# A change to a kernel

A Trainium2 kernel in raw Bass. Each change is traced through the code before it is run; then its result is given, and at the end why.

## The inputs

From the reference program:

~~~python
D_MODEL = 1024
BATCH = 1
SEQ = 1024
DEPTH = 1
DEC_BATCH = 8
DEC_SEQ = 1
PAST_LEN = 1024
PAGE_SIZE = 128
GROUPS = ((128, 1), (512, 4), (2048, 16))
N_GROUPS = 3
HD_A = 64
H_G = D_MODEL // 256
A_QKV = N_GROUPS * 3 * H_G * HD_A
A_OUT = H_G * HD_A
Q_BLOCK = 128
ATTN_SCALE = HD_A ** -0.5
N_BUCKETS = 32
REL_MAX_DIST = 2048
HB = D_MODEL // 128
DK = 128
DV = 128
B_QK = HB * DK
B_V = HB * DV
CONV_W = 4
CONV_DIM = 2 * B_QK + B_V
CHUNK = 64
N_IN = A_QKV + CONV_DIM + B_V + 2 * HB + 2 * D_MODEL
SPLIT_IDX = [A_QKV, A_QKV + CONV_DIM, A_QKV + CONV_DIM + B_V, A_QKV + CONV_DIM + B_V + HB,
             A_QKV + CONV_DIM + B_V + 2 * HB, A_QKV + CONV_DIM + B_V + 2 * HB + D_MODEL]
D_FF = -(-8 * D_MODEL // (3 * 256)) * 256
EPS = 1e-6
kernel_name = "hybrid_dilated_attn_gated_deltanet_decode_step"
_drawn_inputs = setup_inputs
def setup_inputs(seed: int = 0) -> dict:
    key = jax.random.key(seed)
    ks = jax.random.split(key, 22)
    f32 = jnp.float32
    nrm = lambda k, shape: jax.random.normal(k, shape, f32)
    lens = [min(w, PAST_LEN) for (w, _) in GROUPS]
    dt = jnp.exp(jax.random.uniform(ks[12], (DEPTH, HB), f32, math.log(1e-3), math.log(1e-1)))
    return {
        'x_prompt': nrm(ks[0], (BATCH, SEQ, D_MODEL)),
        'x_sample': nrm(ks[1], (DEC_BATCH, DEC_SEQ, D_MODEL)),
        'cache_kv_w128': nrm(ks[2], (DEPTH, DEC_BATCH, lens[0], 2, H_G, HD_A)),
        'cache_kv_w512': nrm(ks[3], (DEPTH, DEC_BATCH, lens[1], 2, H_G, HD_A)),
        'cache_kv_w2048': nrm(ks[4], (DEPTH, DEC_BATCH, lens[2], 2, H_G, HD_A)),
        'state_delta': 0.1 * nrm(ks[5], (DEPTH, DEC_BATCH, HB, DK, DV)),
        'state_conv': nrm(ks[6], (DEPTH, DEC_BATCH, CONV_W - 1, CONV_DIM)),
        'rel_bias': 0.5 * nrm(ks[7], (N_BUCKETS, N_GROUPS * H_G)),
        'norm_pre_mix': 1.0 + 0.02 * nrm(ks[8], (DEPTH, D_MODEL)),
        'w_in': nrm(ks[9], (DEPTH, D_MODEL, N_IN)) * D_MODEL ** -0.5,
        'conv_w': nrm(ks[10], (DEPTH, CONV_W, CONV_DIM)) * CONV_W ** -0.5,
        'a_log': jnp.log(jax.random.uniform(ks[11], (DEPTH, HB), f32, 1.0, 16.0)),
        'dt_bias': dt + jnp.log(-jnp.expm1(-dt)),
        'norm_delta': 1.0 + 0.02 * nrm(ks[13], (DEPTH, DV)),
        'w_branch_a': nrm(ks[14], (DEPTH, A_OUT, D_MODEL)) * A_OUT ** -0.5,
        'w_branch_b': nrm(ks[15], (DEPTH, B_V, D_MODEL)) * B_V ** -0.5,
        'w_out': nrm(ks[16], (DEPTH, D_MODEL, D_MODEL)) * D_MODEL ** -0.5,
        'norm_post_mix': 1.0 + 0.02 * nrm(ks[17], (DEPTH, D_MODEL)),
        'norm_pre_ffn': 1.0 + 0.02 * nrm(ks[18], (DEPTH, D_MODEL)),
        'w_ffn_in': nrm(ks[19], (DEPTH, D_MODEL, 2 * D_FF)) * D_MODEL ** -0.5,
        'w_ffn_out': nrm(ks[20], (DEPTH, D_FF, D_MODEL)) * D_FF ** -0.5,
        'norm_post_ffn': 1.0 + 0.02 * nrm(ks[21], (DEPTH, D_MODEL)),
    }
def setup_inputs(seed=0):
    import zlib
    import numpy as np
    out = dict(_drawn_inputs(seed))
    spreads = {}
    factors = {'norm_delta': 3.446, 'norm_post_mix': 3.485, 'norm_pre_ffn': 3.508, 'norm_post_ffn': 4.752}
    for name, (base, spread) in spreads.items():
        noise = np.random.default_rng([zlib.crc32(name.encode()), seed]).standard_normal(out[name].shape)
        drawn = base * np.exp(spread * noise) if base else spread * noise
        out[name] = __import__('jax').numpy.asarray(drawn.astype(out[name].dtype))
    for name, factor in factors.items():
        out[name] = (out[name] * factor).astype(out[name].dtype)
    return out
~~~

## The kernel

This version passes the check below. Parts that the changes do not touch are left out, as marked.

~~~python
import math
from contextlib import ExitStack
import concourse.bass as bass
from concourse import mybir
FP = mybir.dt.float32
FR = mybir.dt.float32r
ACT = mybir.ActivationFunctionType
ALU = mybir.AluOpType
AX = mybir.AxisListType
P = 128
D = 1024
L = 1024
NS = 8
NT = L // P
T = L + NS
KT = D // P
NG, HA, HD = 3, 4, 64
HB, DK = 8, 128
LEVELS = 3
# ... lines 20 to 30 left out
CS = 28
class Event:
    def __init__(self, sem, per=1, skip=0):
        self.sem, self.per, self.skip = sem, per, skip
    def at(self, turn, step=1):
# ... lines 36 to 40 left out
    def upto(self, n):
        while self.need is not None and self.need <= n:
            self.need = next(self.steps, None)
# ... lines 44 to 49 left out
def build(nc, a, o):
    ctx = ExitStack()
    with ctx:
        n_names = [0]
        def sb(stack, name, shape, dt=FP):
            return stack.enter_context(nc.sbuf_tensor(name, shape, dt))
        def right(stack, name, shape, dt=FP):
            return stack.enter_context(nc.sbuf_tensor(name, shape, dt, side="right"))
        def pb(stack, name):
            return stack.enter_context(nc.psum_tensor(name, [P, 512], FP))
        live = []
        def sem(name):
            n_names[0] += 1
            live.append(nc.alloc_semaphore(name=f"{name}_{n_names[0]}"))
            return live[-1]
        def pool_sem(name):
            n_names[0] += 1
            return nc.alloc_semaphore(name=f"{name}_{n_names[0]}")
# ... lines 68 to 83 left out
        ident = sb(early, "ident", [P, P])
        norm_dv = sb(early, "norm_dv", [P, 1])
        conv_new = sb(early, "conv_new", [P, 24, 3 + NS])
        ident_ones = sb(early, "ones", [P, P])
        banks = [pb(ctx, f"bank{i}") for i in range(8)]
# ... lines 89 to 117 left out
            def load(sp, i, j, n, t):
                sp.wait_ge(made[j].sem, made[j].at(i, 0))
                sp.dma_start(rows[j][:n], row_tile(t)).then_inc(loaded[j].sem, 16)
# ... lines 121 to 217 left out
        oa_s = sb(oa_stack, "oa_s", [P, 2, NS]); qT_s = sb(oa_stack, "qT_s", [P, NG, 2, NS])
# ... lines 219 to 227 left out
        def beta_decay_steps(s):
# ... lines 229 to 237 left out
            ld, sp_hi, sp_lo, pj, evac, tr, tk = (sem(n) for n in ("ld", "shi", "slo", "pj", "ev", "tr", "tk"))
            dv, ac, mm = sem("dve_step"), sem("act_step"), sem("mm")
            def load(sp):
                with nc.allow_non_contiguous_dma(reason="16 columns"):
                    sp.dma_start(raw[:], w_in[:, :, BA0:BA0 + 16]).then_inc(ld, 16)
                sp.dma_start(par[:, 0], a["a_log"][0].partition_broadcast(P)).then_inc(ld, 16)
                sp.dma_start(par[:, 1], a["dt_bias"][0].partition_broadcast(P)).then_inc(ld, 16)
                sp.dma_start(tri[:], a["c_sums"].rearrange("n p f -> p n f")).then_inc(ld, 16)
# ... lines 246 to 292 left out
            def dve_second(v):
                v.wait_ge(dv, 1)
                v.wait_ge(tr, 1)
                src = banks[3][:, :16 * NT].rearrange("p (i c) -> p c i", c=16)
# ... lines 297 to 322 left out
                part = [banks[4][:, 64 * i:64 * i + 64].rearrange("p (h c) -> p h c", h=HB) for i in range(2)]
# ... lines 324 to 331 left out
            def over(eng):
# ... lines 333 to 339 left out
        kvs_scr = dram("kvs_scr", (NS, NG, 2, HA * HD))
# ... lines 341 to 348 left out
        def dram_rows(g, t, x):
            if g == 0:
                return x[t * P:(t + 1) * P]
            if g == 1:
# ... lines 353 to 362 stand in the diff
                act.dma_start(table[32:33], a["c_ones"][0:1, :NG * HA]).then_inc(ld, 16)
                act.dma_start(onehot[:], a["c_onehot"]).then_inc(ld, 16)
            def store(sp):
                sp.wait_ge(cp, NG * HA)
                sp.dma_start(bias_scr.rearrange("n p x -> p n x"), res[:]).then_inc(out, 16)
                sp.wait_ge(out, 16)
            def products(pe, n):
                if n == 0:
                    pe.wait_ge(spread, 1)
# ... lines 372 to 375 left out
            def widen(v):
                v.wait_ge(ld, 48)
                nc.vector.tensor_copy(wide[:], table[:].unsqueeze(2).to_broadcast([33, NG * HA, P])).then_inc(spread, 1)
            def copies(v, n):
                v.wait_ge(mm, n + 1)
                nc.vector.tensor_copy(res[:, n], banks[4 + n % 4][:, :3 * P]).then_inc(cp, 1)
            def over(eng, stored):
                eng.wait_ge(cp, NG * HA)
# ... lines 384 to 390 stand in the diff
                    kv_hi = right(weights, "a_kv_hi", [P, KT, KV], FR); q_hi = right(weights, "a_q_hi", [P, KT, Q], FR)
# ... lines 392 to 403 stand in the diff
                tile_done = [ev("tile_done", 3, 1) for j in range(2)]
# ... lines 405 to 421 stand in the diff
                pT = sb(s, "a_pT", [P, HA * 2 * P])
                os_ = sb(s, "a_os", [P, 2, HA * HS]); nm = sb(s, "a_nm", [P, 2, HA])
                N = dict(kv_hi=1, kv_lo=1, q_hi=1, q_lo=1, kvd=9, kv_ev=9, ktd=8, kt_ev=8, qd=6, q_ev=6, qs=1,
                         sd=8, st=16, mx=8, nm=8, ex=8, ptd=8, pt_ev=8, pv=8, oe=8)
# ... lines 426 to 428 left out
                kvo = [sem("a_kvo") for _ in range(NG)]
                oso = [sem("a_oso") for _ in range(2)]
                KVO = (3, 6, 10)
# ... lines 432 to 450 left out
                def wt(eng, name, g, k):
                    if E[name].at(g, k) > 0:
                        eng.wait_ge(E[name].sem, E[name].at(g, k))
# ... lines 454 to 515 left out
                def _(sp):
                    def load(g, part):
                        c0 = g * 3 * HA * HD
                        if part == "kv":
                            wt(sp, "kvd", g, 0)
                            sp.dma_start(kv_raw[:], w_in[:, :, c0 + Q:c0 + Q + KV]).then_inc(kv_ld, 16)
                        else:
                            wt(sp, "qd", g, 0)
                            sp.dma_start(q_raw[:], w_in[:, :, c0:c0 + Q]).then_inc(q_ld, 16)
                    bias_store(sp)
                    beta_over(sp)
                    for g in range(NG):
# ... lines 528 to 532 left out
                        for t in range(NT + 1):
# ... lines 534 to 538 left out
                            elif g == 2:
                                wt(sp, "kv_ev", g, t + 1)
                                sp.dma_start(dram_rows(2, t, out), kv[:, t]).then_inc(kvo[g], 16)
                            elif (g == 0 and t == NT - 1):
                                wt(sp, "kv_ev", g, t + 1)
                                sp.dma_start(out, kv[:, t]).then_inc(kvo[g], 16)
                            elif g == 1 and t % 2:
                                wt(sp, "kv_ev", g, t + 1)
                                sp.dma_start(out[t // 2::4], kv[:, t]).then_inc(kvo[g], 16)
                        if g + 1 < NG:
                            load(g + 1, "kv"); load(g + 1, "q")
# ... lines 550 to 563 stand in the diff
                                         os_[:, t % 2]).then_inc(oso[t % 2], 16)
                    for j in range(2):
                        sp.wait_ge(oso[j], NG * NT // 2 * 16)
                    for g in range(NG):
                        sp.wait_ge(kvo[g], KVO[g] * 16)
                @block.tensor
                def _(pe):
# ... lines 571 to 577 left out
                    def kv_steps(g):
                        for t in range(NT + 1):
                            n = P if t < NT else NS
                            sel = key_rows(g, t) if t < NT else (lambda x: x[:, L:])
# ... lines 582 to 594 left out
                    def scores(g, t):
                        wt(pe, "st", g, 2 * t - 2 if g == AHEAD and t else 2 * t)
                        ks = blocks(g, t)
                        sel = key_rows(g, t)
# ... lines 599 to 741 left out
                def _(v):
                    def out_copy(g, t):
                        wt(v, "pv", g, t + 1)
                        for e in range(2):
                            src = banks[4][:].rearrange("p (m e w) -> p m e w", m=2, e=2)[:, :, e, 64 * e:64 * e + 64]
# ... lines 747 to 766 left out
                    def tile(g, t, fill):
# ... lines 768 to 771 left out
                        for e in range(2):
                            src = banks[e][:].rearrange("p (h k) -> p h k", h=2)[:, :, ks]
                            if g == AHEAD:
                                src = banks[5 * (t % 2) + e][:, :256].rearrange("p (m k) -> p m k", m=2)
# ... lines 776 to 799 left out
                    v.wait_ge(kv_half, 1)
                    split_lo(v, kv_lo[:, :4], kv_raw[:, :4], kv_hi[:, :4])
# ... lines 802 to 808 stand in the diff
            def step(self, ins, mark=None):
                self.n += 1
# ... lines 811 to 816 left out
        def pair_block(name, turns, nk_a, rhs_a, rhs_b, w_a, w_b, gates, out_scr, prelude, used, last_y, after):
            next_weights, next_rows, next_w0_hi, next_w0_lo, next_hi, next_lo = after
            nk = nk_a + KT
            with ExitStack() as s, nc.Block() as block:
# ... lines 821 to 829 left out
                group = [sem("p_group") for _ in range(2)]; tile_done = [sem("p_tile") for _ in range(2)]
# ... lines 831 to 1191 left out
        def last_rows(src_scr, weight, norm_w, resid, resid_s, out, out_s, w_raw, st_raw, st0):
            KC, CHUNKS, SLOTS = FT // 2, 2, 4
# ... lines 1194 to 1239 left out
                        def rows(n):
                            sp.wait_ge(lo_d[n % 2], n // 2)
                            load_rows(sp, n)
# ... lines 1243 to 1472 left out
            def rows(sp):
                for j in range(2):
                    sp.dma_start(st_raw[j][:, :KT - 1], src[:, :KT - 1, j * P:(j + 1) * P]).then_inc(st_ld[j], 16)
# ... lines 1476 to 1490 left out
        def row_block(name, src_scr, nk, chunks, weight, norm_w, resid, out, next_norm, w_raw, w0, st_raw, st_hi, st_lo,
# ... lines 1492 to 1496 left out
            with ExitStack() as s, nc.Block() as block:
# ... lines 1498 to 1551 left out
                    def load(sp, q, i, j, n):
                        sp.wait_ge(lo_d[j], 1 + use(q, i, j))
                        if isinstance(i, int) and i == 1 and j == 0:
                            sp.wait_ge(*y_stored)
                        if not (isinstance(i, int) and i == 0):
                            sp.dma_start(st_raw[j][:, :, :n], src[:, q * kc:(q + 1) * kc, bass.ds((2 * i + j) * P, n)]
                                         ).then_inc(st_ld[j], 16)
                        if q == chunks - 1:
                            sp.wait_ge(normed[j], 1 + 2 * i)
                            sp.dma_start(xr[j][:n], resid(2 * i + j)).then_inc(xld[j], 16)
# ... lines 1562 to 1626 left out
                def _(act):
# ... lines 1628 to 1677 left out
                    def turn_in(act, i, j, n):
# ... lines 1679 to 1681 left out
                        for half in range(2):
                            src = banks[4 + 2 * j + half][:].rearrange("p (k c) -> p k c", k=4)[:, :, :n]
# ... lines 1684 to 1697 left out
                def _(v):
# ... lines 1699 to 1740 left out
                    def turn_in(v, i, j, n):
                        if next_norm is None:
                            return
                        for half in range(2):
                            v.wait_ge(next_hi[j], 2 * i + half + 1)
                            src = banks[4 + 2 * j + half][:].rearrange("p (k c) -> p k c", k=4)[:, :, :n]
# ... lines 1747 to 1749 left out
                    def split_weights(v, q):
                        for n in range(pieces):
                            m = q * pieces + n
                            if m == 0:
                                continue
                            v.wait_ge(w_hid, m + 1)
                            split_lo(v, w_lo[m][:], w_raw[m % slots][:, 0], w_hi[m][:]).then_inc(w_lod, 1)
# ... lines 1757 to 1778 stand in the diff
                    last = nc.tensor.transpose(banks[3 + k // 12][:, (k % 12) * CS:(k % 12 + 1) * CS],
                                               rows[:, k * P:(k + 1) * P], ident[:CS, :CS])
                last.then_inc(tr, 1)
            def take(v):
                nc.vector.memset(eps_col[:], EPS).then_inc(ev_, 1)
                for m in range(3):
                    nc.vector.memset(pre[m][:, 0:3], 0.0)
                v.wait_ge(tr, 1)
                for b in range(2):
                    src = banks[3 + b][:, :12 * CS].rearrange("p (k c) -> p k c", c=CS)
                    nc.vector.tensor_copy(conv_state[:, 12 * b:12 * b + 12], src[:, :, :24])
                    last = nc.vector.tensor_scalar(conv_wt[:, 12 * b:12 * b + 12], src[:, :, 24:], 0.5, None,
                                                   ALU.mult)
                last.then_inc(ev_, 1)
# ... lines 1793 to 1823 stand in the diff
                def rows(g, part):
# ... lines 1825 to 1835 stand in the diff
                        sp.dma_start(scr[:], self_[:]).then_inc(moved, 16)
                        sp.wait_ge(moved, 16)
                        for b in range(NS):
                            sp.dma_start(self_r[HA * b:HA * b + HA], scr[b].rearrange("g h -> h g")).then_inc(moved, 16)
                else:
                    for g in range(NG):
                        sp.dma_start(v_c[:NKEY[g], g], rows(g, 1)).then_inc(v_ld, 16)
# ... lines 1843 to 1855 left out
            def spread_q(pe, g):
# ... lines 1857 to 1860 left out
                for b in range(NS):
                    dst = q_banks[b // 2][:, 256 * (b % 2):256 * (b % 2) + 256]
                    nc.tensor.matmul(dst, sel[:, b:b + 1].to_broadcast([NS, P]), q_lo[:, g], start=True, stop=False)
                    last = nc.tensor.matmul(dst, sel[:, b:b + 1].to_broadcast([NS, P]), q_hi[:, g], start=False, stop=True)
                last.then_inc(ten, 1)
            def turn_scores(pe):
# ... lines 1867 to 1873 stand in the diff
                for g in range(NG):
                    k = NKEY[g]
                    last = nc.tensor.transpose(banks[7][:k, g * R:(g + 1) * R], S[:, g, :k], ident[:R, :R])
                last.then_inc(ten, 1)
                made(pe, "diag")
                nc.tensor.matmul(banks[5][:NS, :NG * R], of_row[:], pdiag[:].rearrange("p g r -> p (g r)"),
                                 start=True, stop=True).then_inc(ten, 1)
# ... lines 1881 to 1904 stand in the diff
                                                 .to_broadcast([33, NS, HA]))
                last.then_inc(vec, 1)
                nc.vector.tensor_copy(sel[:], ident[:NS, :NS]).then_inc(vec, 1)
                turned(v, "q_turned")
                nc.vector.memset(S[:], 0.0)
                nc.vector.tensor_copy(q_row[:, 0:2].rearrange("p g c -> p (g c)"), banks[6][:NS, :])
                nc.vector.tensor_copy(q_row[:, 2], banks[7][:NS, :256]).then_inc(vec, 1)
                made(v, "q_rows")
                nc.vector.tensor_copy(q_hi[:], q_row[:]).then_inc(vec, 1)
                made(v, "q_split", -1)
                split_lo(v, q_lo[:], q_row[:], q_hi[:]).then_inc(vec, 1)
                nc.vector.tensor_tensor(own[:, :, 0], q_row[:], own[:, :, 0], ALU.mult).then_inc(vec, 1)
                made(v, "own_products")
# ... lines 1918 to 1933 stand in the diff
                turned(v, "biased")
                v.wait_ge(moved, 16 * 9)
                nc.vector.tensor_copy(of_row[:], banks[5][:R, 400:400 + NS])
# ... lines 1937 to 1940 left out
                last.then_inc(vec, 1)
# ... lines 1942 to 1947 left out
            def probabilities(v):
                v.wait_ge(exped, 2)
                nc.vector.reciprocal(st[:, 3:4], st[:, 2:3]).then_inc(vec, 1)
                made(v, "inverse")
                nc.vector.tensor_scalar(S[:], S[:], st[:, 3:4], None, ALU.mult).then_inc(vec, 1)
                made(v, "probs")
                nc.vector.tensor_copy(pself_r[:], S[:, :, P]).then_inc(vec, 1)
                made(v, "own_probs")
                nc.vector.tensor_tensor(pdiag[:], ident[:R, :R].unsqueeze(1).to_broadcast([R, NG, R]),
# ... lines 1957 to 1976 stand in the diff
        def merge_steps(s, vec, exped, f):
            def made(eng, n):
                eng.wait_ge(vec, VECTOR["merge"] + n)
# ... lines 1980 to 1982 left out
            def load(sp):
                for g in range(NG):
                    sp.dma_start(stats[:, g].rearrange("p t n h -> p t (n h)"),
                                 att_scr[g].rearrange("(t p) w -> p t w", p=P)[:, :, DEN:]).then_inc(st_ld, 16)
                sp.dma_start(merged[:], att_scr[0].rearrange("(t p) w -> p t w", p=P)[:, :, :DEN]).then_inc(rows_ld, 16)
# ... lines 1988 to 1990 left out
            def weights(v):
# ... lines 1992 to 2014 left out
            def rows(pool, t, x):
                def weight(g):
                    return f[:, g, t].unsqueeze(2).to_broadcast([P, HA, HD])
                y = merged[:, t].rearrange("p (h d) -> p h d", h=HA)
                of = [x[:, g].rearrange("p (h d) -> p h d", h=HA) for g in range(2)]
                pool.dma_start(x, att_scr[1:, t * P:(t + 1) * P, :DEN].rearrange("g p c -> p g c")).then_inc(x_ld, 16)
                if t == 0:
                    made(pool, 8)
                    pool.wait_ge(rows_ld, 16)
                nc.gpsimd.tensor_tensor(y, y, weight(0), ALU.mult)
                pool.wait_ge(x_ld, 16 * t + 16)
                nc.gpsimd.tensor_tensor(of[0], of[0], weight(1), ALU.mult)
                nc.gpsimd.tensor_tensor(of[1], of[1], weight(2), ALU.mult).then_inc(row, 1)
                pool.wait_ge(row, 3 * t + 1)
                nc.gpsimd.tensor_tensor(y, y, of[0], ALU.add).then_inc(row, 1)
                pool.wait_ge(row, 3 * t + 2)
                nc.gpsimd.tensor_tensor(y, y, of[1], ALU.add).then_inc(row, 1)
# ... lines 2032 to 2044 stand in the diff
            with ExitStack() as place:
# ... lines 2046 to 2061 stand in the diff
            t_sb = [sb(s, f"t_sb{b}", [P, 4, P]) for b in range(2)]
            u_sb = [sb(s, f"u_sb{b}", [P, 4, P]) for b in range(2)]
            x_sb = [w_t[:, 4 * b:4 * b + 4] for b in range(2)]
            u_val = sb(s, "u_val", F8)
            qe = u_val[:].rearrange("p a b -> p (a b)")
            vnew = [sb(s, f"vnew{j}", [P, P]) for j in range(2)]
            state = [sb(s, f"state{j}", [P, P]) for j in range(2)]
            gate = [sb(s, f"gate{m}", [P, T]) for m in range(2)]
            base = sb(s, "base", [NB * NT, SUB * SUB]); prod = sb(s, "base_prod", [NB * NT, SUB * SUB // 4])
            ub = sb(s, "ub", F8)
# ... lines 2072 to 2078 left out
            conv_rows = [x[:3 + NS, :D] for x in (*gate, tanh)]
# ... lines 2080 to 2098 left out
            GATES, CONVS = "ab", "qkv"
            STEPS = 3 * KT
# ... lines 2101 to 2117 left out
                return {0: "a", 1: "q", 2: "k", 3: "v", 4: "b", 5: "z"}
            def begun_before(h, m):
                return h == 0 and m < FIRST
# ... lines 2121 to 2127 stand in the diff
                kind = turn_tiles(h)
                return kind, min(kind), max(kind) + 1, not is_last(h)
            def wait(eng, event, turn, step):
                if not (isinstance(turn, int) and event.at(turn, step) <= 0):
                    eng.wait_ge(event.sem, event.at(turn, step))
            def inc(ins, name):
                ins.then_inc(E[name].sem, 1)
            def wt(eng, name, i, k):
                wait(eng, E[name], i, k)
# ... lines 2137 to 2165 left out
            def project_act(act, h, prev):
# ... lines 2167 to 2172 left out
                def read_out(m, g):
# ... lines 2174 to 2186 left out
                    src = banks[g][:, :G3]
# ... lines 2188 to 2198 left out
                def tanh_of(n):
                    wait(act, conv, h, 7 * n + 7)
                    wait(act, silu, h, n)
                    nc.scalar.activation(tanh[:], qkv[n][:], ACT.Tanh).then_inc(thalf.sem, 1)
# ... lines 2203 to 2211 left out
                for m in range(first, end + 1):
                    n, x, before = m * STEPS, kind.get(m, "end"), kind.get(m - 1, "none")
# ... lines 2214 to 2217 left out
                    if before in GATES:
                        yield n + KT + 1
                        gate_out(GATES.index(before))
# ... lines 2221 to 2227 stand in the diff
                        yield n + 3 * KT
                        read_out(m, 2)
                    if m + 2 < end and (h or m + 2 > FIRST + 1):
# ... lines 2231 to 2246 left out
            def project_dve(v, h, prev):
# ... lines 2248 to 2266 left out
                for m in range(first, end + 1):
                    n, x, before = m * STEPS, kind.get(m, "end"), kind.get(m - 1, "none")
                    if before in CONVS:
# ... lines 2270 to 2277 left out
                        st = conv_state[:, k8].rearrange("p o (b j) -> p (o b) j", j=3)
# ... lines 2279 to 2701 left out
            with nc.Block() as block:
                @block.sync
                def _(sp):
                    def load(h, prev, recur=False):
                        for m, kind in turn_tiles(h).items():
                            if prev is None and m <= FIRST:
                                continue
                            if m == 3 and recur:
                                base_to(sp, prev)
                            if m == 5 and recur:
                                base_from(sp, prev)
                            j, u = m % 2, m // 2
# ... lines 2714 to 2725 stand in the diff
                    load(HB, HB - 1)
                    def ob_load(h):
                        if h < 3:
                            wait(sp, conv, HB, 0); wt(sp, "cn", HB, 0)
                        elif h < 5:
                            wait(sp, wlo[0], HB, 1); wait(sp, wlo[1], HB, 1)
# ... lines 2732 to 2764 left out
                        pool.dma_start(o["delta_s"][0, :, h].rearrange("b k v -> k b v"), S0[:]).then_inc(s_out, 16)
                    pool.wait_ge(s_out, 16 * HB)
                @block.tensor
# ... lines 2768 to 2774 stand in the diff
                            fill.upto(PE_SPREAD[g])
                            if g == 0:
                                constants_over(pe)
# ... lines 2778 to 2859 left out
        with ExitStack() as s:
# ... lines 2861 to 2863 left out
            w_raw = [right(s, f"o_wr{j}", [P, D]) for j in range(4)]
# ... lines 2865 to 2876 left out
def shape_constants():
# ... lines 2878 to 2883 left out
    mask = np.stack([np.where(j > i, far, -far), np.where(j >= i, far, -far)])
    levels = np.stack([(i // (2 * s) == j // (2 * s)) & ((i // s) % 2 == 1) & ((j // s) % 2 == 0)
                       for s in (16, 32, 64)])
    onehot = np.zeros((33, NG, 3 * P), f)
    onehot_s = np.zeros((33, NG, P + 1), f)
    onehot[32], onehot_s[32] = -far, -far
# ... lines 2890 to 2893 left out
        step, last = (2, HD - 1) if g == 2 else (1, P)
# ... lines 2895 to 2901 left out
        onehot_s[bucket[0], g, P] = 1
        onehot_s[32, g, P] = 0
# ... lines 2904 to 2930 left out
~~~

## The check

Each version is built for the chip and then run in the instruction-level simulator with its race detector on. The run must end, and the outputs must be finite and agree with the reference within bounds. A version can fail by a data race, a semaphore race, a deadlock, NaN or inf, wrong values, a read of memory that it has not written, or a refusal by the build. The simulator fills memory that was never written with NaN and refuses most reads of bytes that still belong to an earlier tile. The race detector takes semaphore waits and drains, with what follows from them, as order. Queue order serves between TensorE's matmuls and transposes, except in the row-tile case below; on another engine it does not order a compute instruction's write after an earlier compute instruction's read, whatever the distance. It also counts as data races, when nothing orders them, two engines on one PSUM bank and 32-partition quadrant, reads included; two matmuls from different row tiles of one tiling mode into one bank and quadrant; and two Pool instructions in which different Q7 cores both read or both write the same 16 partitions, the cores being counted from each operand's start partition. A wait on an engine's compute instruction covers its earlier compute instructions. Most reads of SBUF or PSUM bytes last written under another tensor's name are refused, padding included.

## Change 1, to the kernel above

~~~diff
--- before.py
+++ after.py
@@ -353,10 +353,9 @@
                 c, n = t // 2, t % 2
                 return x[c + 4 * P * n:c + 4 * P * n + 4 * P - 3:4]
             return x[t::NT]
-        def bias_steps(s):
+        def bias_steps(s, res):
             table = sb(s, "bias_table", [33, NG * HA]); onehot = sb(s, "onehot", [33, NG, 3 * P])
             wide = sb(s, "bias_wide", [33, NG * HA, P])
-            res = sb(s, "bias_res", [P, NG * HA, 3 * P])
             ld, spread, mm, cp, out = sem("b_ld"), sem("b_spread"), sem("b_mm"), sem("b_cp"), sem("b_out")
             def load(act):
                 act.dma_start(table[:32], a["rel_bias"]).then_inc(ld, 16)
@@ -384,7 +383,7 @@
                 if stored:
                     eng.wait_ge(out, 16)
             return load, store, products, widen, copies, over, (ld, spread, mm)
-        def attention_block(used, begun, hd, hd_keys):
+        def attention_block(used, begun, hd, hd_keys, hd_rest):
             with ExitStack() as s:
                 KV, Q = 2 * HA * HD, HA * HD
                 with ExitStack() as weights:
@@ -392,12 +391,22 @@
                     with ExitStack() as place:
                         kv_raw = right(place, "a_kv_raw", [P, KT, KV]); q_raw = right(place, "a_q_raw", [P, KT, Q])
                     kv_lo = right(weights, "a_kv_lo", [P, KT, KV], FR); q_lo = right(weights, "a_q_lo", [P, KT, Q], FR)
+                    with ExitStack() as place:
+                        bias_res = right(place, "bias_res", [P, NG * HA, 3 * P])
+                    kv1, kT1 = right(weights, "a_kv1", [P, NT, KV]), right(weights, "a_kT1", [P, 2, L])
                     right(weights, "a_rest", [P, 32])
                 w_raw = [right(hd, f"w_raw{j}", [P, KT, P]) for j in range(2)]
                 w_hi = [right(hd, f"w_hi{j}", [P, KT, P], FR) for j in range(2)]
                 w_lo = [right(hd, f"w_lo{j}", [P, KT, P], FR) for j in range(2)]
                 pre = [right(hd, f"pre{m}", [P, 3 + T]) for m in range(2)]
+                mask, level_mask = right(hd, "mask", [P, 2, P]), right(hd, "level_mask", [P, LEVELS, P])
+                with ExitStack() as place:
+                    conv_rows = right(place, "conv_rows", [CS, 3 * D])
+                qkv = [right(hd, f"qkv{m}", [P, T]) for m in range(3)]
                 k_c = [right(hd_keys, f"sa_k{j}", [P, NS, HA * HD]) for j in range(2)]
+                own = right(hd_keys, "sa_own", [NS, NG, 2, HA * HD]); table_s = right(hd_keys, "sa_table", [33, NG * HA])
+                onehot_s = right(hd_keys, "sa_onehot", [33, NG, P + 1]); right(hd_rest, "a_rest1", [P, 464])
+                conv_ld, own_ld = sem("cs_ld"), sem("sa_const")
                 wld = [sem("w_loaded") for j in range(2)]
                 whi = [ev("w_hi", 3, 1) for j in range(2)]
                 wlo = [ev("w_lo", 3, 1) for j in range(2)]
@@ -405,17 +414,16 @@
                 group = [ev("group", 6, 2) for g in range(2)]
                 evac = [ev("evac", 6, 2) for g in range(3)]
                 cn, k_ld = ev("cn", 3), [sem("sa_k") for _ in range(2)]
-                begun.extend([*wld, *k_ld, cn.sem, *(e.sem for e in whi + wlo + tile_done + group + evac)])
+                begun.extend([conv_ld, own_ld, *wld, *k_ld, cn.sem, *(e.sem for e in whi + wlo + tile_done + group + evac)])
                 with ExitStack() as place:
                     norm_memory = norm_buffers(place)
                 kv0, kT0 = sb(s, "a_kv0", [P, NT, KV]), sb(s, "a_kT0", [P, 2, L])
                 with ExitStack() as place:
                     (bias_load, bias_store, bias_products, bias_wide, bias_copies, bias_over,
-                     bias_early) = bias_steps(place)
+                     bias_early) = bias_steps(place, bias_res)
                     (beta_load, beta_pe, beta_pe2, beta_act1, beta_act, beta_act2, beta_dve1, beta_dve2,
                      beta_over, beta_early) = beta_decay_steps(place)
-                kv2 = kv0, sb(s, "a_kv1", [P, NT, KV])
-                kT2 = kT0, sb(s, "a_kT1", [P, 2, L])
+                kv2, kT2 = (kv0, kv1), (kT0, kT1)
                 qT = sb(s, "a_qT", [P, 2, T])
                 bias = sb(s, "a_bias", [P, HA, 2 * P])
                 sc = [sb(s, f"a_sc{j}", [P, HA, 2 * P]) for j in range(2)]
@@ -550,14 +558,27 @@
                         if g == AHEAD:
                             wt(sp, "kvd", g, 9)
                             wt(sp, "qd", g, 6)
+                            wt(sp, "pv", g - 1, NT)
+                            sp.wait_ge(kvo[g - 1], KVO[g - 1] * 16)
                             for m in (2, 3):
                                 head_load(sp, m)
+                            sp.dma_start(conv_rows[:24], a["state_conv"][0].rearrange("b j c -> (b j) c")).then_inc(conv_ld, 16)
+                            sp.dma_start(conv_rows[24:28], a["conv_w"][0]).then_inc(conv_ld, 16)
+                            sp.dma_start(mask[:], a["c_mask"].rearrange("n p f -> p n f")).then_inc(conv_ld, 16)
+                            sp.dma_start(level_mask[:], a["c_levels"].rearrange("n p f -> p n f")).then_inc(conv_ld, 16)
+                            sp.dma_start(norm_dv[:], a["norm_delta"].rearrange("o d -> d o")).then_inc(conv_ld, 16)
                             for n, (name, every) in enumerate((("cache_kv_w128", 1), ("cache_kv_w512", 4))):
                                 sp.dma_start(k_c[n][:], a[name][0].rearrange("b r s h d -> r b s (h d)")[::every, :, 0]
                                              ).then_inc(k_ld[n], 16)
                         for t in range(NT):
                             if g == AHEAD and t == 3:
                                 head_load(sp, 4)
+                                sp.dma_start(table_s[:32], a["rel_bias"]).then_inc(own_ld, 16)
+                                sp.dma_start(table_s[32:33], a["c_ones"][0:1, :NG * HA]).then_inc(own_ld, 16)
+                                sp.dma_start(onehot_s[:], a["c_onehot_s"]).then_inc(own_ld, 16)
+                                for x in range(NG):
+                                    sp.wait_ge(kvo[x], KVO[x] * 16)
+                                sp.dma_start(own[:], kvs_scr).then_inc(own_ld, 16)
                             wt(sp, "oe", g, t + 1)
                             wt(sp, "ex", g, t + 1)
                             sp.dma_start(dram_rows(g, t, att_scr[g]),
@@ -802,7 +823,8 @@
                     wt(v, "kv_hi", 0, 1)
                     inc(split_lo(v, kv_lo[:, 4:], kv_raw[:, 4:], kv_hi[:, 4:]), "kv_lo")
                     groups(v, kv_steps, beta_rest, q_part, tile, 1)
-                return w_raw, w_hi, w_lo, pre, k_c, wld, whi, wlo, tile_done, group, evac, cn, k_ld
+                return (w_raw, w_hi, w_lo, pre, qkv, mask, level_mask, (k_c, conv_rows, own, table_s, onehot_s), wld, whi, wlo,
+                        tile_done, group, evac, cn, k_ld, conv_ld, own_ld)
         class Chain:
             def __init__(self, eng, sem_):
                 self.eng, self.sem, self.n, self.marks = eng, sem_, 0, {}
@@ -1757,22 +1779,17 @@
                     for q in range(chunks):
                         tiles_of(v, q, stage, split_weights, finish, turn_in)
         norm_sems, begun = [], []
-        hd, hd_keys = ExitStack(), ExitStack()
-        w_raw, w_hi, w_lo, pre, k_c, wld, whi, wlo, tile_done, group, evac, cn, k_ld = (
-            attention_block(norm_sems, begun, hd, hd_keys))
-        hd_keys.close()
+        hd, hd_keys, hd_rest = ExitStack(), ExitStack(), ExitStack()
+        (w_raw, w_hi, w_lo, pre, qkv, mask, level_mask, first_inputs, wld, whi, wlo, tile_done, group, evac, cn, k_ld, conv_ld,
+         own_ld) = attention_block(norm_sems, begun, hd, hd_keys, hd_rest)
+        hd_rest.close()
+        k_c = first_inputs[0]
         for x in norm_sems:
             nc.release_semaphore(x)
             live.remove(x)
         att_stack.close()
         def constant_steps(rows):
-            ld, tr, ev_ = sem("cs_ld"), sem("cs_tr"), sem("cs_ev")
-            def load(sp):
-                sp.dma_start(rows[:24], a["state_conv"][0].rearrange("b j c -> (b j) c")).then_inc(ld, 16)
-                sp.dma_start(rows[24:28], a["conv_w"][0]).then_inc(ld, 16)
-                sp.dma_start(mask[:], a["c_mask"].rearrange("n p f -> p n f")).then_inc(ld, 16)
-                sp.dma_start(level_mask[:], a["c_levels"].rearrange("n p f -> p n f")).then_inc(ld, 16)
-                sp.dma_start(norm_dv[:], a["norm_delta"].rearrange("o d -> d o")).then_inc(ld, 16)
+            ld, tr, ev_ = conv_ld, sem("cs_tr"), sem("cs_ev")
             def turn(pe):
                 pe.wait_ge(ld, 80)
                 for k in range(24):
@@ -1793,31 +1810,33 @@
                 v.wait_ge(ev_, 2)
             def over(eng):
                 eng.wait_ge(ev_, 2)
-            return load, turn, take, over
+            return turn, take, over
         R = NS * HA
         NKEY = (P, P, 64)
+        KEY_ROWS = (slice(0, P), slice(0, P), slice(64, P))
         VECTOR = dict(replicated=1, q_rows=3, q_split=5, own_products=6, self_made=7, merge=7, weighted=15, q_used=15,
                       k_used=16, gathered=22, scaled=23, top=24, maxed=25, inverse=26, probs=27, own_probs=28, diag=29,
-                      p_copied=30, taken=31)
-        TENSOR = dict(q_turned=1, biased=2, spread=3, sc_turned=6, p_turned=7, self_spread=8, pv_done=9)
+                      p_copied=30, own_head=31, taken=32)
+        TENSOR = dict(q_turned=1, biased=2, spread=3, sc_turned=6, p_turned=7, self_spread=8, pv_done=9, o_turned=10)
         def sample_attention(s, v_c, k_c, vec, ten, exped):
             def made(eng, what, n=0):
                 eng.wait_ge(vec, VECTOR[what] + n)
             def turned(eng, what, n=0):
                 eng.wait_ge(ten, TENSOR[what] + n)
-            q_row = v_c[:NS, 2, :NG]; own = sb(s, "sa_own", [NS, NG, 2, HA * HD])
+            q_row = v_c[:NS, 2, :NG]
+            _, _, own, table, onehot = first_inputs
             sc = sb(s, "sa_sc", [P, NG, R]); S = sb(s, "sa_S", [R, NG, P + 1]); bias = sb(s, "sa_bias", [R, NG, P + 1])
             self_r = sb(s, "sa_selfr", [R, NG]); pself_r = sb(s, "sa_pselfr", [R, NG])
-            table = sb(s, "sa_table", [33, NG * HA]); trep = sb(s, "sa_trep", [33, NG, NS, HA])
-            onehot = sb(s, "sa_onehot", [33, NG, P + 1])
+            trep = sb(s, "sa_trep", [33, NG, NS, HA])
             self_ = sb(s, "sa_self", [NS, NG, HA]); by_row = sb(s, "sa_by_row", [NS, NS, HA])
             of_row = sb(s, "sa_of_row", [R, NS]); pdiag = sb(s, "sa_pdiag", [R, NG, R])
-            pd = sb(s, "sa_pd", [NS, NG, 2, NS, 2]); sel = sb(s, "sa_sel", [NS, NS], FR)
+            pd = sb(s, "sa_pd", [NS, NG, R]); by_head = sb(s, "sa_by_head", [R, HA]); o_rows = sb(s, "sa_orows", [R, HA, HD])
+            sel = sb(s, "sa_sel", [NS, NS], FR)
             q_hi, q_lo = sb(s, "sa_qhi", [NS, NG, HA * HD], FR), sb(s, "sa_qlo", [NS, NG, HA * HD], FR)
             q_banks = [banks[n] for n in (3, 4, 6, 7)]
-            st = sb(s, "sa_st", [R, 4]); pT = sb(s, "sa_pT", [P, NG, R])
+            st = sb(s, "sa_st", [R, 4]); pT = sb(s, "sa_pT", [P, NG, NS * (R + HA)])
             k_ld.append(sem("sa_k")); v_ld = sem("sa_v")
-            const_ld, moved = sem("sa_const"), sem("sa_moved")
+            const_ld, moved = own_ld, sem("sa_moved")
             scr = dram("sa_scr", (NS, NG, HA))
             names = (("cache_kv_w128", 1), ("cache_kv_w512", 4), ("cache_kv_w2048", 16))
             def load(sp, stage):
@@ -1825,11 +1844,7 @@
                     name, every = names[g]
                     return a[name][0].rearrange("b r s h d -> r b s (h d)")[::every, :, part]
                 if stage == 0:
-                    sp.dma_start(own[:], kvs_scr).then_inc(const_ld, 16)
-                    sp.dma_start(table[:32], a["rel_bias"]).then_inc(const_ld, 16)
-                    sp.dma_start(table[32:33], a["c_ones"][0:1, :NG * HA]).then_inc(const_ld, 16)
-                    sp.dma_start(onehot[:], a["c_onehot_s"]).then_inc(const_ld, 16)
-                    sp.dma_start(k_c[2][:NKEY[2]], rows(2, 0)).then_inc(k_ld[2], 16)
+                    sp.dma_start(k_c[2][KEY_ROWS[2]], rows(2, 0)).then_inc(k_ld[2], 16)
                 elif stage == 1:
                     with nc.allow_non_contiguous_dma(reason="96 scores change partitions"):
                         made(sp, "self_made")
@@ -1867,7 +1882,8 @@
                 made(pe, "k_used", 2 * NG - 1)
                 for g in range(NG):
                     k = NKEY[g]
-                    last = nc.tensor.transpose(banks[6][:R, g * P:g * P + k], sc[:k, g], ident[:k, :k])
+                    last = nc.tensor.transpose(banks[6][:R, g * P:g * P + k], sc[KEY_ROWS[g], g],
+                                               ident[KEY_ROWS[g], KEY_ROWS[g]])
                 last.then_inc(ten, 1)
             def turn_probs(pe):
                 made(pe, "probs")
@@ -1881,24 +1897,27 @@
             def products(pe):
                 made(pe, "p_copied")
                 pe.wait_ge(v_ld, 48)
+                bank = banks[3][:R, :HA * HD]
+                for g in range(NG):
+                    nc.tensor.matmul(bank, pd[:, g], own[:, g, 1], start=(g == 0), stop=False)
+                for b in range(NS):
+                    for g in range(NG):
+                        k = NKEY[g]
+                        last = nc.tensor.matmul(bank, pT[:k, g, R * b:R * b + R], v_c[:k, g, b], start=False,
+                                                stop=(b == NS - 1 and g == NG - 1))
+                last.then_inc(ten, 1)
+                made(pe, "own_head")
                 for m in range(2):
-                    bank = banks[3 + m]
-                    for g in range(NG):
-                        nc.tensor.matmul(bank[:, :2 * NS], own[:, g, 1, m * P:(m + 1) * P],
-                                         pd[:, g, m].rearrange("p b e -> p (b e)"), start=(g == 0), stop=False,
-                                         skip_group_check=True)
-                    for b in range(NS):
-                        for g in range(NG):
-                            k = NKEY[g]
-                            last = nc.tensor.matmul(bank[:, 2 * b:2 * b + 2], v_c[:k, g, b, m * P:(m + 1) * P],
-                                                    pT[:k, g, HA * b + 2 * m:HA * b + 2 * m + 2], start=False,
-                                                    stop=(b == NS - 1 and g == NG - 1), skip_group_check=True)
+                    last = nc.tensor.transpose(banks[4][:, R * m:R * m + R], o_rows[:, 2 * m:2 * m + 2].rearrange("r h d -> r (h d)"),
+                                               ident[:R, :R])
                 last.then_inc(ten, 1)
             def exps(act):
                 made(act, "maxed")
                 nc.scalar.activation(S[:], S[:], ACT.Exp, bias=st[:, 1:2], accum_out=st[:, 2:3]).then_inc(exped, 1)
             def queries(v):
                 v.wait_ge(const_ld, 64)
+                nc.vector.memset(pT[:], 0.0)
+                nc.vector.reduce_sum(by_head[:], ident[:R, :R].rearrange("r (b h) -> r h b", h=HA), AX.X)
                 nc.vector.tensor_copy(by_row[:], ident[:NS, :NS].unsqueeze(2).to_broadcast([NS, NS, HA]))
                 for g in range(NG):
                     last = nc.vector.tensor_copy(trep[:, g], table[:, g * HA:(g + 1) * HA].unsqueeze(1)
@@ -1918,16 +1937,16 @@
                 nc.vector.reduce_sum(self_[:].rearrange("p g h -> p (g h)"),
                                      own[:, :, 0].rearrange("p g (h d) -> p g h d", h=HA), AX.X).then_inc(vec, 1)
             def scores(v, g):
-                k = NKEY[g]
+                k = KEY_ROWS[g]
                 v.wait_ge(k_ld[g], 16)
                 turned(v, "spread", g)
                 for n in range(4):
-                    part = k_c[g][:k, 2 * n:2 * n + 2]
-                    last = nc.vector.tensor_tensor(part, part, q_banks[n][:k, :].rearrange("p (b c) -> p b c", b=2),
+                    part = k_c[g][k, 2 * n:2 * n + 2]
+                    last = nc.vector.tensor_tensor(part, part, q_banks[n][k, :].rearrange("p (b c) -> p b c", b=2),
                                                    ALU.mult)
                 last.then_inc(vec, 1)
                 made(v, "q_used", 2 * g + 1)
-                nc.vector.reduce_sum(sc[:k, g], k_c[g][:k].rearrange("p b (h d) -> p (b h) d", h=HA), AX.X
+                nc.vector.reduce_sum(sc[k, g], k_c[g][k].rearrange("p b (h d) -> p (b h) d", h=HA), AX.X
                                      ).then_inc(vec, 1)
             def softmax(v):
                 turned(v, "sc_turned")
@@ -1957,20 +1976,17 @@
                                         pself_r[:].unsqueeze(2).to_broadcast([R, NG, R]), ALU.mult).then_inc(vec, 1)
                 turned(v, "p_turned")
                 for g in range(NG):
-                    nc.vector.tensor_copy(pT[:NKEY[g], g], banks[7][:NKEY[g], g * R:(g + 1) * R])
+                    nc.vector.tensor_copy(pT[:NKEY[g], g].rearrange("p (b c) -> p b c", c=R + HA)[:, :, :HA],
+                                          banks[7][:NKEY[g], g * R:(g + 1) * R].rearrange("p (b h) -> p b h", h=HA))
                 turned(v, "self_spread")
-                for g in range(NG):
-                    src = banks[5][:NS, g * R:(g + 1) * R].rearrange("p (b m e) -> p m b e", m=2, e=2)
-                    last = nc.vector.tensor_copy(pd[:, g], src)
-                last.then_inc(vec, 1)
+                nc.vector.tensor_copy(pd[:], banks[5][:NS, :NG * R].rearrange("p (g r) -> p g r", g=NG)).then_inc(vec, 1)
             def take(v):
                 turned(v, "pv_done")
-                for m in range(2):
-                    for e in range(2):
-                        rows = slice(64 * e, 64 * e + 64)
-                        src = banks[3 + m][rows, :2 * NS].rearrange("p (b e) -> p b e", e=2)[:, :, e]
-                        last = nc.vector.tensor_copy(oa_s[rows, m], src)
-                last.then_inc(vec, 1)
+                nc.vector.tensor_tensor(o_rows[:], banks[3][:R, :HA * HD].rearrange("r (h d) -> r h d", h=HA),
+                                        by_head[:].unsqueeze(2).to_broadcast([R, HA, HD]), ALU.mult).then_inc(vec, 1)
+                turned(v, "o_turned")
+                nc.vector.reduce_sum(oa_s[:], banks[4][:, :2 * R].rearrange("p (m b h) -> p m b h", m=2, h=HA), AX.X
+                                     ).then_inc(vec, 1)
                 made(v, "taken")
             return (load, turn_q, bias_products, spread_q, turn_scores, turn_probs, products, exps, queries, scores, softmax,
                     probabilities, take)
@@ -2032,13 +2048,11 @@
                 pool.wait_ge(row, 3 * t + 3)
             return load, exps, weights, rows
         hs = ExitStack()
-        mask = sb(hs, "mask", [P, 2, P]); level_mask = sb(hs, "level_mask", [P, LEVELS, P])
         eps_col = sb(hs, "eps_col", [P, 1])
         conv_state = sb(hs, "conv_state", [P, 24, 24]); conv_wt = sb(hs, "conv_wt", [P, 24, 4])
         pre.append(sb(hs, "pre2", [P, 3 + T]))
         def heads_block(used):
             s = hs
-            qkv = [sb(s, f"qkv{m}", [P, T]) for m in range(3)]
             qc, kc, vc = qkv
             tanh, z_half = sb(s, "tanh", [P, T]), sb(s, "z_half", [P, T])
             F8 = [P, NT, P]
@@ -2046,16 +2060,16 @@
                 m_f = sb(s, "m_f", [P, NG, NT, HA])
                 vec, ten, exped = sem("pro_dve"), sem("pro_pe"), sem("pro_exp")
                 v_c = sb(place, "sa_v", [P, NG, NS, HA * HD])
-                constants_load, constants_turn, constants_take, constants_over = constant_steps(
-                    v_c[:CS, :2].rearrange("p g b c -> p (g b c)")[:, :3 * D])
-                k_c.append(sb(place, "sa_k2", [P, NS, HA * HD]))
+                constants_turn, constants_take, constants_over = constant_steps(first_inputs[1])
+                k_c.append(v_c[:, 2])
                 (sa_load, sa_turn_q, sa_bias, sa_spread, sa_turn_sc, sa_turn_p, sa_products, sa_exps, sa_q, sa_scores, sa_softmax,
                  sa_probs, sa_take) = sample_attention(place, v_c, k_c, vec, ten, exped)
                 (merge_load, merge_exps, merge_weights, merge_rows) = merge_steps(place, vec, exped, m_f)
+            hd_keys.close()
             zs = sb(s, "zs", [P, T])
             k_tok = sb(s, "k_tok", F8); vb = sb(s, "vb", F8); kbe, kdec = right(hd, "kbe", F8), right(hd, "kdec", F8)
             ot = k_tok
-            ea = sb(s, "ea", F8); eq = sb(s, "eq", F8)
+            ea, eq = right(hd, "ea", F8), right(hd, "eq", F8)
             sqb = kbe[:, :4]
             w_t, q_dec = right(hd, "w_t", F8), right(hd, "q_dec", F8)
             col = sb(s, "col", [P, 10, NT])
@@ -2121,7 +2135,7 @@
             def is_last(h):
                 return isinstance(h, int) and h == HB
             FIRST = 4
-            PE_SPREAD, PE_SC, PE_P = (0, 104, 116), 128, 136
+            PE_SPREAD, PE_SC, PE_P = (104, 110, 118), 128, 136
             V_SPREAD, V_SC, A_SC = (0, 0, 90), 94, 113
             OB_STEP = [66, 74, 82, 90, 98, 106, 114]
             def bounds(h):
@@ -2221,7 +2235,10 @@
                     if m < end and fresh:
                         yield n + 2 * KT
                         read_out(m, 1)
-                    if before in CONVS:
+                    if before in CONVS and (h or m > 3):
+                        if m == FIRST and not h:
+                            yield n + 2 * KT + 1
+                            tanh_of(0)
                         yield n + 2 * KT + 2
                         tanh_of(CONVS.index(before))
                     if m < end and fresh:
@@ -2714,12 +2731,10 @@
                             wait(sp, wlo[j], h, u)
                             sp.dma_start(w_raw[j][:], w_in[:, :, bass.ds(
                                 columns[kind] + (prev if kind in GATES else h) * P, P)]).then_inc(wld[j], 16)
-                    constants_load(sp)
                     merge_load(sp)
                     sa_load(sp, 0)
                     load(0, None)
                     sa_load(sp, 1)
-                    constants_over(sp)
                     sa_load(sp, 2)
                     with sp.Fori(0, HB - 1) as i:
                         load(i + 1, i, True)
@@ -2768,7 +2783,7 @@
                 def _(pe):
                     def prologue(fill):
                         sa_turn_q(pe)
-                        fill.upto(52)
+                        fill.upto(100)
                         constants_turn(pe)
                         sa_bias(pe)
                         for g in range(NG):
~~~

### Trace

1. Hunks in order.
 - `bias_steps` takes `res`. `bias_res`, `a_kv1`, `a_kT1` move to the right stack.
 - `hd` gains `mask`, `level_mask`, `conv_rows` under `qkv`. `hd_keys` gains `own`, `table_s`, `onehot_s`. `hd_rest` holds a pad. Semaphores `conv_ld`, `own_ld` are new.
 - sp in the attention block issues nine more DMAs behind new waits.
 - `constant_steps` loses its load. `KEY_ROWS` puts group 2's keys on partitions 64-127 of `v_c[:, 2]`.
 - P·V is recast as [32, 256] in bank 3, with transposes into bank 4. Counters `own_head` and `o_turned` are added.
 - `ea`, `eq` go right. `PE_SPREAD`, the fill before `constants_turn` and the position of `tanh_of(0)` change.

2. Right-stack bytes per partition. `weights`: kv_hi 16384, q_hi 8192 (24576); kv_lo and q_lo to 49152; kv1 to 65536; kT1 to 73728; `a_rest` to 73856. `bias_res` is 12·384·4 = 18432, at 49152-67584. `hd`: six weight tiles to 24576; two `pre` of 4140, padded to 4160, to 32896; masks 2560 to 35456; qkv 3·4128 to 47840; k_c 16384 to 64224; own 6144 to 70368; table 64 to 70432; onehot 1548, padded to 1568, to 72000; pad 1856 to 73856. Both stacks end at the same byte, and the left side gives up what the right gains. No growth is seen.

3. Do the early DMAs land on live bytes? conv_rows (12288 B from 35456) and the masks lie over kv_lo and q_lo, whose readers are covered by `wt(sp, "kvd", g, 9)` and `wt(sp, "qd", g, 6)`. k_c starts at 47840, over q_lo and kv1. own, table and onehot lie over kv1 and kT1. With `g == AHEAD` the last group (g = 2), that group uses kv0/kT0 and group 1 uses kv1/kT1. `wt(sp, "pv", g - 1, NT)` covers the PE reads, since a wait covers earlier instructions. `kvo[g - 1]` at 6·16 covers the DMA reads of kv1. These bytes are free.

4. `own` reads DRAM `kvs_scr`. The waits on `kvo[x]` at 48, 96 and 160 precede it. The counts agree with the printed stores: 1, 4 and 8 prompt stores and, by difference, two others each. The Trainium skill's DMA page says a DMA that reads what an earlier one wrote must wait for its full completion count, and this one does.

5. Could sp block at the `pv` wait? Its store loop for g - 1 has already waited `oe` of tile NT, which follows pv. That wait adds nothing new. `kvo[2]` at t == 3 depends on evacuations, not on later stores. This holds as far as the printed lines go.

6. kv1 over `bias_res`: formerly kv1 and kT1 (24576 B) lay over the table, onehot, wide and part of res, so their writers already needed `bias_over`. Now qT, bias and sc lie over the tables and the beta buffers. Formerly qT and bias lay over res and beta. The calls of `over` on act and v are left out. sp does `bias_store` and `beta_over` first. Nothing printed shows a gap.

7. Semaphore totals: `conv_ld` gets five DMAs = 80, against `pe.wait_ge(ld, 80)`. `own_ld` gets 4·16 = 64, against `v.wait_ge(const_ld, 64)`. Both are in `begun`, so they are handed over like `wld`.

8. conv_rows is read under its own name by `constants_turn`, and qkv is written later by the convolutions. Those need `conv_state`, which `take` produces after `v.wait_ge(tr, 1)`. So the write follows the transposes. All 28 rows × 3072 columns are written.

9. `v_c[:, 2]` has three tenants: q_row on partitions 0-7, keys on 64-127, values later on 0-63. Stage 1 on sp waits `self_made` (7), after the q_row readers q_hi, q_lo and own products (≤6). Stage 2 loads values only afterwards. conv_rows no longer lies in v_c, so dropping `constants_over(sp)` loses nothing there.

10. Scores for g = 2: k_c, q_banks and sc all start at partition 64, one quadrant. `sc[64:, 2]` is written and is transposed with `ident[64:, 64:]`. Is that a row-tile clash in bank 6? The other two transposes have K = 128 and this one is K = 64 at row 64. They are different tiling modes, so the check's one-mode rule does not bite. Output columns are 256-319, as before.

11. pT: 288 columns per group. The copy writes at 36b + h, h < 4. Block b read by PE is 32b..32b+31, so nonzeros fall at offset 4b + h. For b = 0: 0-3; b = 3: 108-111 inside 96-127; b = 7: 252-255 inside 224-255. Everything else in the read range is zero from the memset, which precedes by several vec/ten round trips.

12. Matmul shapes: pd[:, g] [8, 32] with own [8, 256]; pT [k, 32] with v_c [k, 256]. One start, one stop, 1 KiB in bank 3. pd[b, r] is nonzero only where row r belongs to b. `by_head[r, h]` is 1 where r % 4 == h. The masked product keeps head h of row 4b + h. After the transpose, summing over the h rows gives oa_s[64e + d, m, b] for head 2m + e. Values are right. DVE has only one PSUM input per instruction.

13. Counters: p_copied 30, take's product 31, its sum 32. ten: pv_done 9, o_turned 10. PE now stops in `products` for `own_head`. Does DVE need later PE steps before `take`? The caller's order is left out, so a cycle is neither shown nor excluded.

14. Fill order. FIRST = 4 and STEPS = 24, so tile 4 covers steps 97-120 and `upto(52)` issued none. Now 97-100 go before `constants_turn`. Formerly PE passed step 104 before spread(1), while DVE takes `scores(1)` at step 0. Tile 4's weights therefore do not need DVE steps past 0. Whether the split precedes `constants_take` is in lines left out. 110 and 118 stay in tile 4, whose banks were evacuated earlier.

15. `tanh_of(0)`: the event skips of 1 and 2 and head loads of 2, 3, 4 suggest q = 2, k = 3, v = 4 for head 0. At m = 3 it is skipped. At m = 4 it comes at 113, then k at 114. `upto(113)` on act runs q's tanh and then the exps, before 114 waits for q's silu. Yields 112, 113, 114, 120 stay ordered. DVE can reach conv q, since PE gets to 118 with only scores 0 and 1.

16. In heads: kbe, kdec, ea, eq sit over k_c. w_t and q_dec sit over own, table and onehot, ending at 72416. Their first writes belong to a head's recurrence, after the prologue. Those lines are left out, but the analogous overlay existed before.

17. Weighing: no printed line gives a fault. The riskiest new access is the DMA into k_c/own over kv1/kT1, closed by `wt(sp, "pv", g - 1, NT)` and `sp.wait_ge(kvo[g - 1], KVO[g - 1] * 16)`. The remaining risk is a cycle through `own_head` or an overlay in unseen lines. The forecast is that the version passes.

Verdict before the run: it passes the check (chance of passing: 73 in 100).

### Result

The version passed the check. It also gave the right result on a Trainium2 chip.

## Why change 1 passed

A near version failed with a data race:

~~~text
RaceCondition: Single-core race (core 0)
WRITE(sa_sel) without proper synchronization with prior op READ(conv_rows) which is PE instruction #1835, but this WRITE is only synchronized with PE instructions through #1816.
Prior Instruction I-3797 :  PE Matmult wait:S[cs_ld_1]>=80 out=[dt.float32@bank3_set:[[512, 128], [1, 28]]] in=[dt.float32@ident_set:[[128, 28], [1, 28]], dt.float32@conv_rows_set:[[3072, 28], [1, 128]]] start_tensor_calc=True stop_tensor_calc=True is_transpose=True tile_size=(32, 128) tile_position=(0, 0) 
Current Instruction I-11048 : DVE TensorCopy out=[dt.float32r@sa_sel_set:[[8, 8], [1, 8]]] in=[dt.float32@ident_set:[[128, 8], [1, 8]]]  update:S[pro_dve_80]++1
~~~

From that version to this one (the hunks that bear on the fault; 8 others are left out):

~~~diff
--- before.py
+++ after.py
@@ -401,8 +401,10 @@
                 pre = [right(hd, f"pre{m}", [P, 3 + T]) for m in range(2)]
                 mask, level_mask = right(hd, "mask", [P, 2, P]), right(hd, "level_mask", [P, LEVELS, P])
+                with ExitStack() as place:
+                    conv_rows = right(place, "conv_rows", [CS, 3 * D])
+                qkv = [right(hd, f"qkv{m}", [P, T]) for m in range(3)]
                 k_c = [right(hd_keys, f"sa_k{j}", [P, NS, HA * HD]) for j in range(2)]
-                conv_rows = right(hd_keys, "conv_rows", [CS, 3 * D])
                 own = right(hd_keys, "sa_own", [NS, NG, 2, HA * HD]); table_s = right(hd_keys, "sa_table", [33, NG * HA])
-                onehot_s = right(hd_keys, "sa_onehot", [33, NG, P + 1]); right(hd_keys, "a_rest1", [P, 472])
+                onehot_s = right(hd_keys, "sa_onehot", [33, NG, P + 1]); right(hd_rest, "a_rest1", [P, 464])
                 conv_ld, own_ld = sem("cs_ld"), sem("sa_const")
                 wld = [sem("w_loaded") for j in range(2)]
@@ -1778,9 +1780,9 @@
                         tiles_of(v, q, stage, split_weights, finish, turn_in)
         norm_sems, begun = [], []
-        hd, hd_keys = ExitStack(), ExitStack()
-        (w_raw, w_hi, w_lo, pre, mask, level_mask, first_inputs, wld, whi, wlo, tile_done, group, evac, cn, k_ld, conv_ld,
-         own_ld) = attention_block(norm_sems, begun, hd, hd_keys)
+        hd, hd_keys, hd_rest = ExitStack(), ExitStack(), ExitStack()
+        (w_raw, w_hi, w_lo, pre, qkv, mask, level_mask, first_inputs, wld, whi, wlo, tile_done, group, evac, cn, k_ld, conv_ld,
+         own_ld) = attention_block(norm_sems, begun, hd, hd_keys, hd_rest)
+        hd_rest.close()
         k_c = first_inputs[0]
-        hd_keys.close()
         for x in norm_sems:
             nc.release_semaphore(x)
@@ -2050,5 +2054,4 @@
         def heads_block(used):
             s = hs
-            qkv = [sb(s, f"qkv{m}", [P, T]) for m in range(3)]
             qc, kc, vc = qkv
             tanh, z_half = sb(s, "tanh", [P, T]), sb(s, "z_half", [P, T])
@@ -2059,10 +2062,11 @@
                 v_c = sb(place, "sa_v", [P, NG, NS, HA * HD])
                 constants_turn, constants_take, constants_over = constant_steps(first_inputs[1])
-                k_c.append(sb(place, "sa_k2", [P, NS, HA * HD]))
+                k_c.append(v_c[:, 2])
                 (sa_load, sa_turn_q, sa_bias, sa_spread, sa_turn_sc, sa_turn_p, sa_products, sa_exps, sa_q, sa_scores, sa_softmax,
                  sa_probs, sa_take) = sample_attention(place, v_c, k_c, vec, ten, exped)
                 (merge_load, merge_exps, merge_weights, merge_rows) = merge_steps(place, vec, exped, m_f)
+            hd_keys.close()
             zs = sb(s, "zs", [P, T])
-            k_tok, vb = right(hd, "k_tok", F8), right(hd, "vb", F8); kbe, kdec = right(hd, "kbe", F8), right(hd, "kdec", F8)
+            k_tok = sb(s, "k_tok", F8); vb = sb(s, "vb", F8); kbe, kdec = right(hd, "kbe", F8), right(hd, "kdec", F8)
             ot = k_tok
             ea, eq = right(hd, "ea", F8), right(hd, "eq", F8)
~~~

The easiest place to break was the lifetime of `conv_rows`. PE reads it in `constants_turn`, after `sa_turn_q(pe)` and `fill.upto(100)`. DVE writes `sel` in `queries` before `turned(v, "q_turned")`, with no wait on those transposes.

In the near version `conv_rows` sat in `hd_keys`, and `hd_keys.close()` ran before `heads_block`. Left-side prologue tiles could then take its bytes. The message names exactly this pair: WRITE(sa_sel) against READ(conv_rows) by PE #1835, with DVE synchronised only through #1816.

Here `conv_rows` lies under `qkv`, which stays open in `hd`, so left-side tiles cannot reach it. `hd_keys.close()` comes after `sample_attention` and `merge_steps` have allocated, so their tiles also miss `k_c`, `own`, `table_s` and `onehot_s`.

What does share the bytes is `qkv`. The convolutions need `conv_state` and `conv_wt`, which `take` writes after `v.wait_ge(tr, 1)`. The convolution writes themselves are left out.

The deciding rule comes from the check and the message: a write over another tensor's bytes needs an order by waits or drains, or what follows from them, after another engine's last read of them. The allocation order comes from the code.

The trace in hindsight. The forecast was right, but the main risk was only half closed. Step 8 closes `qkv` over `conv_rows` through `v.wait_ge(tr, 1)`. No step asks which left-side tiles may enter the right region, or why `hd_keys.close()` moved, and step 17 ranks the DMA over kv1/kT1 as riskiest.

The byte sums of steps 2 and 16 (73856, 72416), the counts 80 and 64 in step 7, and the offsets of step 11 recount correctly.

Steps 5, 6, 13, 14, 15 and 16 rest partly on left-out lines, and step 15 guesses the order of head 0's tiles. The pass settles step 13's open cycle and the overlay doubts of steps 6 and 16 for the check.

To carry over. When a buffer filled early for a later block lives on a stack that is closed, list every tile allocated after the close, from the other side too. For each tile that can reach those bytes, find the wait or drain between the last read and its first write.
